# A change to a kernel

A Trainium2 kernel in raw Bass. Each change is traced through the code before it is run; then its result is given, and at the end why.

## The inputs

From the reference program:

~~~python
D_MODEL = 1024
BATCH = 1
SEQ = 512
DEPTH = 2
GRID_W = 64
CTX_LEN = 256
HEAD_DIM = 64
ROPE_BASE = 10000.0
NORM_EPS = 1e-6
BLOCK = 128
A_HEADS = 8
A_KV_HEADS = 2
A_GROUP = A_HEADS // A_KV_HEADS
A_WINDOW = 128
A_WIDTH = A_HEADS * HEAD_DIM
A_KV_WIDTH = A_KV_HEADS * HEAD_DIM
B_INNER = D_MODEL
B_HEAD_DIM = 64
B_HEADS = B_INNER // B_HEAD_DIM
B_GROUPS = 2
B_HPG = B_HEADS // B_GROUPS
B_STATE = 128
B_CONV = 5
B_CHUNK = 128
B_XBC = B_INNER + 2 * B_GROUPS * B_STATE
C_HEADS = D_MODEL // (2 * HEAD_DIM)
C_VDIM = 2 * HEAD_DIM
C_WIDTH = C_HEADS * C_VDIM
EVEN_SPLITS = (A_WIDTH, A_KV_WIDTH, A_KV_WIDTH, A_WIDTH, B_INNER, B_XBC, 2 * B_HEADS)
EVEN_IN = A_WIDTH + A_KV_WIDTH + A_KV_WIDTH + A_WIDTH + B_INNER + B_XBC + 2 * B_HEADS
EVEN_MIX = A_WIDTH + B_INNER
ODD_IN = 4 * C_WIDTH
N_EVEN = (DEPTH + 1) // 2
N_ODD = DEPTH // 2
kernel_name = 'hybrid_swa_ssd_diffattn_prefix_trunk'
~~~

The reference program's inputs, by name, type and shape:

~~~text
x: float32 [1, 512, 1024]
c: float32 [1, 1024]
ctx: float32 [1, 256, 1024]
c_ctx: float32 [1024]
mod_w: float32 [2, 1024, 3072]
mod_b: float32 [2, 3072]
norm_w: float32 [2, 1024]
ev_w_in: float32 [1, 1024, 3872]
ev_w_out: float32 [1, 1536, 1024]
ev_q_norm: float32 [1, 64]
ev_k_norm: float32 [1, 64]
ev_sink: float32 [1, 8]
ev_conv_w: float32 [1, 5, 1536]
ev_conv_b: float32 [1, 1536]
ev_dt_bias: float32 [1, 2, 16]
ev_a_log: float32 [1, 2, 16]
ev_d_skip: float32 [1, 16]
ev_ssm_norm: float32 [1, 1024]
od_w_in: float32 [1, 1024, 4096]
od_w_out: float32 [1, 1024, 1024]
od_q_norm: float32 [1, 64]
od_k_norm: float32 [1, 64]
od_lambda: float32 [1, 4, 64]
od_head_norm: float32 [1, 128]
~~~

## The kernel

This version passes the check below. Parts that the changes do not touch are left out, as marked.

~~~python
from contextlib import ExitStack
import math
import numpy as np
import concourse.bass as bass
from concourse import mybir
P = 128
D = 1024
KD = D // P
SEQ, CTX = 512, 256
NX, NC = SEQ // P, CTX // P
NT = NX + NC
TOK = SEQ + CTX
HD = 64
SLAB = 512
# ... lines 15 to 20 left out
A_W = A_HEADS * HD
# ... lines 22 to 36 left out
C_HEADS, C_V = 8, 128
LAMBDA_INIT = 0.8 - 0.6 * math.exp(-0.3)
SCALE = HD ** -0.5
# ... lines 40 to 47 left out
ROW_TAP, ROW_CONVB, ROW_SSM, ROW_HEAD = 0, TAPS * FT, TAPS * FT + FT, TAPS * FT + FT + KD
ROWS2 = ROW_HEAD + 1
SEGS = (("x", 0, SEQ, NX), ("c", SEQ, CTX, NC))
Z_PARTS = 4
def stages_layer0():
    st = [("params", 0), ("params", 1)]
# ... lines 54 to 66 left out
    fill = [("ga", f, s) for f in range(4) for s in range(2)]
# ... lines 68 to 88 left out
    fill = [("z", t, n) for n in range(2) for t in range(NT)]
# ... lines 90 to 96 left out
    fill = [part for z in fill for part in [("zpart",) + z[1:] + (j,) for j in range(Z_PARTS - 1)] + [z]]
# ... lines 98 to 100 left out
    for n in range(len(heads) + 3):
# ... lines 102 to 113 left out
        if not fill and after_z:
            st.append(after_z.pop(0))
            if after_z and after_z[0][0] in ("ytr", "ynorm"):
                st.append(after_z.pop(0))
    st += after_z + [("gatesum", 0)]
    st += [("out0", 0, t) for t in range(NT)]
    for t in range(NT):
        st += [("out0", 1, t)]
        if t < NT - 1:
            st += [("norm", 1, t)]
    return st
# ... lines 125 to 161 stand in the diff
def count_stages():
    seen, out = {}, {}
    for s in STAGES:
        seen[s[0]] = seen.get(s[0], 0) + 1
        out[s] = seen[s[0]]
    return out, seen
AT, TOTAL = count_stages()
assert len(AT) == len(STAGES)
# ... lines 170 to 176 stand in the diff
    kind = stage[0]
    if kind == "mod":
        return [stage]
    if kind == "xbc":
        return [("xbc", stage[1] // 4)]
    if kind in ("kvdt", "q", "ga"):
        return [(kind,)]
    if kind == "z":
        return [("z", stage[2])]
    if kind == "out0":
# ... lines 187 to 192 stand in the diff
    for _k in slabs_of(_s):
        if _k not in LAST_USE:
            SLABS.append(_k)
# ... lines 196 to 206 left out
FIRST_STEP = ((1, NT - 1), (0, NX))
# ... lines 208 to 219 left out
SC1 = ordinal(("sc1",))
HEADU = ordinal(("q", "k1", "q1"))
HEADN = {s: n - NT for s, n in HEADU.items()}
# ... lines 223 to 246 left out
def build(nc, ins, out):
# ... lines 248 to 252 left out
    with ExitStack() as ctx:
        def sb(name, width, dt=F32):
            return ctx.enter_context(nc.sbuf_tensor(name, [P, width], dt))[:, :]
        def sem(name):
            return ctx.enter_context(nc.semaphore(name))
        ps = ctx.enter_context(nc.psum_tensor("ps", [P, 8, 512], F32))[:, :, :]
        ring = sb("ring", RING * KD * SLAB)
        hT = sb("hT", KD * TOK).rearrange("p (k t) -> p k t", k=KD)
        xs_all = sb("xs_all", NT * D)
# ... lines 262 to 264 left out
        def carve(start, width):
            assert start + width <= POOL, (start, width)
            return pool_mem[:, start:start + width]
        consts = sb("consts", 5 * P)
        ones = sb("ones", P)
# ... lines 270 to 285 left out
        stat = sb("stat", 192)
        ident, le, ge, gt, lt = (consts[:, n * P:(n + 1) * P] for n in range(5))
# ... lines 288 to 315 left out
        qk_sq = carve(S0 + 1280, 640)
        rope_a, rope_b = carve(S0 + 1920, 640), carve(S0 + 2560, 640)
        rope_t = carve(S0 + 3200, 1024).rearrange("p (w a t d) -> p w a t d", w=2, a=2, t=NX)
        rope_raw = carve(3072, 512).rearrange("p (a t d) -> p a t d", a=2, t=NX)
# ... lines 320 to 322 left out
        gate_thz = carve(3584, 2 * 512).rearrange("p (r n) -> p r n", r=2)
        y_junk = carve(3584, D)
# ... lines 325 to 344 stand in the diff
        xs = xin
        x1 = xin
# ... lines 347 to 349 left out
        junk = hT.rearrange("p k t -> p (k t)")[:, 0:D]
        junk1 = carve(7680, D)
# ... lines 352 to 358 left out
        nmax, esink = stat[:, 148:156], stat[:, 156:164]
# ... lines 360 to 362 left out
        head_gain = stat[:, 184:185]
        neg_lam = stat[:, 185:186]
        slab_in = [sem(f"slab_in{n}") for n in range(RING)]
        unit_ready = sem("unit_ready")
        unit_done = [sem(f"unit_done{n}") for n in range(2)]
        const_in, row_in, bc_in, lam_in, rope_in, rope1_in = (sem(n) for n in (
            "const_in", "row_in", "bc_in", "lam_in", "rope_in", "rope1_in"))
        x_in_s = [sem(f"x_in{t}") for t in range(NT)]
        xres_in, gate_in, gate1_in = sem("xres_in"), sem("gate_in"), sem("gate1_in")
        mod_stored, mod_rows = sem("mod_stored"), sem("mod_rows")
        out_stored = sem("out_stored")
        edges_ready, tanh_c, silu_c_ready, cols_ready = (sem(n) for n in (
            "edges_ready", "tanh_c", "silu_c_ready", "cols_ready"))
        sq_ready, rstd_ready, xhat_ready = sem("sq_ready"), sem("rstd_ready"), sem("xhat_ready")
        conv_tanh, silu_ready, tr_ready, tr_done = (sem(n) for n in (
            "conv_tanh", "silu_ready", "tr_ready", "tr_done"))
        dt_exp, dt_dve, dta_ready = sem("dt_exp"), sem("dt_dve"), sem("dta_ready")
        xdt_ready, xw_ready, tri_ready = sem("xdt_ready"), sem("xw_ready"), sem("tri_ready")
        seg_ready, emat_ready, intra_ready = sem("seg_ready"), sem("emat_ready"), sem("intra_ready")
        seg_done = [sem(f"seg_done{n}") for n in range(2)]
        st_ready, st_done, h_ready, intra_done = (sem(n) for n in ("st_ready", "st_done", "h_ready", "intra_done"))
        trn_ready, trn_done = sem("trn_ready"), [sem(f"trn_done{n}") for n in range(2)]
        gate_tanh, head_sq, head_ss, head_rstd, qk_ready = (sem(n) for n in (
            "gate_tanh", "head_sq", "head_ss", "head_rstd", "qk_ready"))
        score_ready, nmax_ready, prob_ready, probn_ready, pt_ready, pt_done = (sem(n) for n in (
            "score_ready", "nmax_ready", "prob_ready", "probn_ready", "pt_ready", "pt_done"))
        gated_y, y_sq, y_rstd, y_ready, x1_ready = (sem(n) for n in (
            "gated_y", "y_sq", "y_rstd", "y_ready", "x1_ready"))
        gates_ready, pads_ready = sem("gates_ready"), sem("pads_ready")
        o_sq, o_rstd, o_ready, o_gated = sem("o_sq"), sem("o_rstd"), sem("o_ready"), sem("o_gated")
# ... lines 393 to 399 stand in the diff
            n = [0]
            def link(instr):
# ... lines 402 to 405 left out
        def wait_unit(eng, stage):
            eng.wait_ge(unit_ready, UNIT[stage] + 1)
        def wait_done(eng, stage):
            n = UNIT[stage]
            eng.wait_ge(unit_done[n % 2], n // 2 + 1)
        def wait_done_upto(eng, stage):
            n = UNIT[stage]
            for m in (n - 1, n):
                eng.wait_ge(unit_done[m % 2], m // 2 + 1)
        def bank_of(stage):
            return ps[:, UNIT[stage] % 2, :]
        def done_sem(stage):
            return unit_done[UNIT[stage] % 2]
        def pair(n):
            b = 2 + 2 * (n % 2)
            return ps[:, b:b + 2, :].rearrange("p b n -> p (b n)")
        pt_bank = ps[:, 6:8, :].rearrange("p b n -> p (b n)")
# ... lines 423 to 429 left out
        def slab_source(key):
# ... lines 431 to 446 left out
            first = {"q1": 0, "k1": D, "v1": 2 * D, "g1": 3 * D}[kind] + key[1] * SLAB
# ... lines 448 to 452 left out
        def _(sp):
# ... lines 454 to 493 left out
        def _(pe):
# ... lines 495 to 503 left out
            def slabs(stage):
                return [slab_landing(key) for key in slabs_of(stage)]
            def project(stage, width, lhs_of, rhs_of, count):
                bank = begin(stage)
                for k in range(count):
                    mm = pe.matmul(bank[:, 0:width], lhs_of(k), rhs_of(k), start=(k == 0), stop=(k == count - 1))
                mm.then_inc(unit_ready, 1)
            def token_major(stage, t, width=SLAB):
                (w,) = slabs(stage)
                project(stage, width, lambda k: hT[:, k, t * P:(t + 1) * P], lambda k: w[:, k, 0:width], KD)
# ... lines 514 to 518 left out
            def turn(stage, blocks):
                bank = begin(stage)
                for j, b in enumerate(blocks):
                    mm = pe.transpose(bank[:, j * P:(j + 1) * P], b, ident)
                mm.then_inc(unit_ready, 1)
# ... lines 524 to 526 left out
            for stage in STAGES:
# ... lines 528 to 664 left out
                elif kind in ("z", "zpart"):
                    t, unit = a[0], ("z",) + a[:2]
                    parted = ("zpart",) + a[:2] + (0,) in AT
                    part = (a[2] if kind == "zpart" else Z_PARTS - 1) if parted else 0
# ... lines 669 to 671 left out
                    for k in range(part * step, (part + 1) * step):
                        mm = pe.matmul(bank, hT[:, k, t * P:(t + 1) * P], w[:, k, :], start=(k == 0),
# ... lines 674 to 676 left out
                elif kind == "score":
# ... lines 678 to 684 left out
                    lhs, tiles = qT[:, i, t * P:(t + 1) * P], local_tiles(t)
                    bank = pair(n)
                    first = 512 - len(tiles) * P
# ... lines 688 to 697 left out
                elif kind == "ptr":
# ... lines 699 to 704 left out
                    for j in range(nb):
                        mm = pe.transpose(pt_bank[:, j * P:(j + 1) * P], prob[:, n % 2, (6 - nb + j) * P:(7 - nb + j) * P],
                                          ident)
                    mm.then_inc(pt_ready, 1)
                elif kind == "pv":
                    t, g = a
                    pe.wait_ge(pt_done, SCORE[("score", t, g, A_GROUP - 1)] + 1)
                    tiles = local_tiles(t) + [NX, NX + 1]
                    bank = begin(stage)
                    for j, kt in enumerate(tiles):
                        mm = pe.matmul(bank, vdup[:, kt, g, :, :], probT[:, j, :, :], start=(j == 0),
                                       stop=(j == len(tiles) - 1))
                    mm.then_inc(unit_ready, 1)
                elif kind == "ytr":
                    k, s = a
                    _, first, _, tiles = SEGS[s]
                    pe.wait_ge(y_ready, at("ynorm", first // P + tiles - 1))
                    turn(stage, [yacc[:, first // P + j, k * P:(k + 1) * P] for j in range(tiles)])
                elif kind == "out0":
# ... lines 724 to 727 left out
                    for k in range(KM):
                        if k % 6 == 0:
                            slab = slab_landing(("out0", n, k // 6))
                        src = gaT[:, k, :] if k < 4 else hT[:, k - 4, :]
                        mm = pe.matmul(bank, src[:, t * P:(t + 1) * P], slab[:, k % 6, :], start=(k == 0),
                                       stop=(k == KM - 1))
                    mm.then_inc(unit_ready, 1)
                elif kind in ("k1", "v1", "q1", "g1"):
                    if stage == ("k1", 0, 0):
                        wait_hT(1)
                    token_major(stage, a[1])
# ... lines 739 to 764 stand in the diff
                        pe.wait_ge(pt_done, len(SCORE))
                    else:
# ... lines 767 to 779 stand in the diff
                                       start=(j == 0), stop=(j == NT - 1))
                    mm.then_inc(unit_ready, 1)
# ... lines 782 to 791 stand in the diff
            V = nc.vector
            def ropes(src, groups, wtab, wrow, token_tile, ta, tb):
                v = src.rearrange("p (h d) -> p h d", d=HD)
                a = ta[:, 0:groups * HD].rearrange("p (h d) -> p h d", d=HD)
                if token_tile >= NX:
                    link(V.tensor_tensor(a, v, wrow.unsqueeze(1).to_broadcast([P, groups, HD]), ALU.mult))
                    return
                cos = wtab[:, 0, token_tile, :].unsqueeze(1).to_broadcast([P, groups, HD])
# ... lines 800 to 829 left out
            for stage in STAGES:
                kind, a = stage[0], stage[1:]
                if kind == "params":
                    wait_unit(dve, stage)
                    dst, count = ((vec1, ROWS1), (vec2, ROWS2))[a[0]]
# ... lines 835 to 972 left out
                elif kind == "state":
                    d, c = a
                    if stage + (0,) in STATEU:
                        first = a in FIRST_STEP
# ... lines 977 to 980 left out
                        for g in range(B_G):
                            n = STATEU[stage + (g,)]
                            dve.wait_ge(st_ready, n + 1)
                            part, src = hst[:, g * 512:(g + 1) * 512], ps[:, (4, 7)[n % 2], :]
                            if first:
                                V.tensor_copy(part, src).then_inc(st_done, 1)
                            else:
                                V.tensor_tensor(part, part, src, ALU.add).then_inc(st_done, 1)
                        dve.wait_ge(st_done, n + 1)
                        V.tensor_copy(stat[:, 186:187], ones[:, 0:1]).then_inc(h_ready, 1)
                elif kind == "ysum":
# ... lines 992 to 994 left out
                    part = yacc[:, c, g * 512:(g + 1) * 512]
                    if (d, c) in FIRST_STEP:
                        dve.wait_ge(xdt_ready, step + 1)
                        V.tensor_tensor(part, part, ps[:, 5 + g, :], ALU.add).then_inc(intra_done, 1)
                    else:
# ... lines 1000 to 1003 left out
                        link(V.tensor_tensor(part, part, y_in[:, g, :], ALU.add))
                elif kind == "ga":
                    f, s = a
                    _, first, count, _ = SEGS[s]
                    n = GATE[stage]
                    dve.wait_ge(gate_tanh, n + 1)
# ... lines 1010 to 1016 stand in the diff
                    if n == 0:
                        dve.wait_ge(rope_in, 16)
                        gain_tables(rope_t, rope_raw, qkw[:, 0:64], qkw[:, 64:128])
                        V.memset(kpad[HD:P, 0, :], 0.0)
                        V.memset(kpad[0:HD, 1, :], 0.0).then_inc(pads_ready, 1)
                    if stage == ("k1", 0, 0):
# ... lines 1023 to 1035 stand in the diff
                    V.tensor_reduce(ss_h[:, 0:groups], sq.rearrange("p (h d) -> p h d", d=HD), AXX, ALU.add
                                    ).then_inc(head_ss, 1)
                    if kind == "q":
                        buf, ta = qk[:, t % 2, :], rope_a
                        ropes(buf[:, 0:A_W], 8, rope_t[:, 0], qkw[:, 0:64], t, rope_a, rope_b)
# ... lines 1041 to 1047 stand in the diff
                    dve.wait_ge(head_rstd, n + 1)
                    if kind == "q":
                        for g in range(A_KV):
                            V.tensor_tensor(
                                buf[:, 0:A_W].rearrange("p (i g d) -> p g i d", g=A_KV, d=HD)[:, g, :, :],
                                ta[:, g * 256:(g + 1) * 256].rearrange("p (i d) -> p i d", d=HD),
                                rs_h[:, 4 * g:4 * g + 4].unsqueeze(2).to_broadcast([P, A_GROUP, HD]), ALU.mult)
                        buf, ta, first, groups = buf[:, A_W:640], ta[:, A_W:640], 8, 2
                    else:
                        first = 0
                    V.tensor_tensor(buf.rearrange("p (h d) -> p h d", d=HD),
                                    ta[:, 0:groups * HD].rearrange("p (h d) -> p h d", d=HD),
                                    rs_h[:, first:first + groups].unsqueeze(2).to_broadcast([P, groups, HD]), ALU.mult
                                    ).then_inc(qk_ready, 1)
                elif kind in ("score", "sc1"):
                    if kind == "score":
# ... lines 1064 to 1066 left out
                        first = 512 - len(local_tiles(t)) * P
# ... lines 1068 to 1079 left out
                elif kind == "pnorm":
                    t, g, i = a
                    n = SCORE[("score",) + a]
                    r, first = n % 8, 512 - len(local_tiles(t)) * P
# ... lines 1084 to 1097 left out
                elif kind == "z":
# ... lines 1099 to 1101 left out
                    V.scalar_tensor_tensor(out=zg, in0=gate_thz[:, n % 2, :], scalar=1.0, in1=bank_of(stage),
                                           op0=ALU.add, op1=ALU.mult).then_inc(done_sem(stage), 1)
                    wait_done(dve, stage)
                    part = yacc[:, t, n_ * SLAB:(n_ + 1) * SLAB]
                    V.tensor_tensor(part, part, zg, ALU.mult).then_inc(gated_y, 1)
# ... lines 1107 to 1111 left out
                elif kind == "ytr":
                    k, s = a
                    if s == 0:
                        wait_unit(dve, stage)
                        V.tensor_scalar(hT[:, k, 0:SEQ], bank_of(stage), vec2[:, ROW_SSM + k:ROW_SSM + k + 1], None,
                                        ALU.mult).then_inc(done_sem(stage), 1)
                elif kind == "gatesum":
                    layer = a[0]
                    if layer == 0:
                        dve.wait_ge(gate_in, 16 * 3)
                        link(V.tensor_tensor(gate_bc, gate_bc, gate_b.unsqueeze(1).to_broadcast([P, 2, D]), ALU.add))
# ... lines 1123 to 1131 stand in the diff
                    if kind == "out0":
# ... lines 1133 to 1144 stand in the diff
                    dve.wait_ge(gate_tanh, n + 1)
                    V.scalar_tensor_tensor(out=g1v[:, t, n_ * SLAB:(n_ + 1) * SLAB], in0=gate_th1, scalar=1.0,
                                           in1=bank_of(stage), op0=ALU.add, op1=ALU.mult
                                           ).then_inc(done_sem(stage), 1)
                elif kind == "comb1":
                    h, t = a
                    n = at(*stage) - 1
                    if n == 0:
                        dve.wait_ge(lam_exp, 1)
                        link(V.tensor_tensor(neg_lam, lam_e[:, 3:4], lam_e[:, 2:3], ALU.subtract))
                        link(V.tensor_scalar(neg_lam, neg_lam, -LAMBDA_INIT, None, ALU.add))
                    dve.wait_ge(prob1_ready, 2 * n + 2)
                    r = (2 * n) % 8
# ... lines 1158 to 1164 stand in the diff
                    h, t = a
                    dve.wait_ge(o_sq, at(*stage))
                    if h % 4 == 0:
                        wait_done(dve, ("g1", h // 4, t))
                    part = g1v[:, t, h * P:(h + 1) * P]
                    r = 2 * (at(*stage) - 1) % 8
                    V.scalar_tensor_tensor(out=part, in0=bank_of(stage)[:, 0:P], scalar=rinv[:, r:r + 1], in1=part,
                                           op0=ALU.mult, op1=ALU.mult).then_inc(done_sem(stage), 1)
                elif kind == "hnorm":
                    h = a[0]
                    dve.wait_ge(o_rstd, h + 1)
                    for tile in range(NX):
                        wait_done(dve, ("pv1", h, tile))
                    g3 = g1v[:, :, h * P:(h + 1) * P]
                    V.tensor_tensor(g3, g3, rs_o[:, h * NX:(h + 1) * NX].unsqueeze(2).to_broadcast([P, NX, P]),
                                    ALU.mult).then_inc(o_ready, 1)
                elif kind == "otr":
# ... lines 1182 to 1188 stand in the diff
            link = chained(act, act_chain)
            A = nc.scalar
            act.dma_start(slab_ap(SLABS[0]), slab_source(SLABS[0])).then_inc(slab_in[0], 16)
            for stage in STAGES:
                kind, a = stage[0], stage[1:]
                if kind == "params" and a[0] == 0:
                    wait_done(act, stage)
                    A.activation(silu_c, vec1[:, 0:16].rearrange("p (r k) -> p r k", r=2), ACT.Tanh, scale=0.5
                                 ).then_inc(tanh_c, 1)
                elif kind == "mod":
# ... lines 1199 to 1204 left out
                    A.copy(part_of(stage), bank_of(stage)).then_inc(done_sem(stage), 1)
# ... lines 1206 to 1231 left out
                elif kind == "trn":
                    layer, k, s = a
                    n = TRN[stage]
                    if n % 2 == 1:
                        _, first, count, _ = SEGS[s]
# ... lines 1237 to 1239 left out
                        for i in range(k, k + 1 + s):
                            last = A.activation(hT[:, i, first:first + count],
                                                bank[:, (i - k) * count:(i - k + 1) * count], ACT.Identity,
                                                scale=gain_cols[:, 8 * s + i:8 * s + i + 1],
                                                bias=mod_cols[:, 16 * s + i:16 * s + i + 1])
# ... lines 1245 to 1281 left out
                elif kind == "seg":
# ... lines 1283 to 1286 left out
                    A.activation(emat[:, n % 3, :], ps[:, 2 + u % 2, :], ACT.Exp).then_inc(seg_done[u % 2], 1)
                elif kind in ("ga", "z", "g1"):
                    n = GATE[stage]
                    count = SEGS[a[1]][2] if kind == "ga" else SLAB
                    wait_unit(act, stage)
                    dst = {"ga": gate_th[:, 0:count], "z": gate_thz[:, n % 2, :], "g1": gate_th1}[kind]
                    back = 2 if kind == "z" else 1
                    if n >= back:
                        wait_done_upto(act, GATES[n - back])
                    if n == 0:
                        act.wait_ge(silu_ready, at("silu", 7))
                    A.activation(dst, bank_of(stage)[:, 0:count], ACT.Tanh, scale=0.5).then_inc(gate_tanh, 1)
                elif kind in ("q", "k1", "q1"):
                    n = HEADU[stage]
                    t = a[-1]
                    wait_unit(act, stage)
                    if kind == "q":
                        if t >= 2:
                            act.wait_ge(tr_ready, TR[("qtr", t - 2)] + 1)
                        buf, sq = qk[:, t % 2, :], qk_sq
# ... lines 1307 to 1319 stand in the diff
                    if t == 0:
                        act.wait_ge(pads_ready, 1)
                    act.wait_ge(tr_ready, TR[stage] + 1)
                    src = pair(TR[stage])
                    at_ = slice(t * P, (t + 1) * P)
                    A.copy(qT[:, :, at_], src[:, 0:512].rearrange("p (i t) -> p i t", i=4))
                    A.copy(kpad[0:HD, 0, at_], src[0:HD, 512:640])
                    A.copy(kpad[HD:P, 1, at_], src[HD:P, 512:640]).then_inc(tr_done, 1)
                elif kind == "expo":
                    t, g, i = a
                    n = SCORE[("score",) + a]
                    r, h, first = n % 8, 4 * g + i, 512 - len(local_tiles(t)) * P
                    act.wait_ge(nmax_ready, n + 1)
                    A.activation(esink[:, r:r + 1], sink[:, h:h + 1], ACT.Exp, bias=nmax[:, r:r + 1])
                    A.activation(prob[:, n % 2, first:768], pair(n)[:, first:768], ACT.Exp, bias=nmax[:, r:r + 1],
                                 scale=SCALE, accum_out=rsum[:, r:r + 1]).then_inc(prob_ready, 1)
# ... lines 1336 to 1352 left out
                elif kind == "ytr":
                    k, s = a
                    if s == 1:
                        wait_unit(act, stage)
                        A.activation(hT[:, k, SEQ:TOK], bank_of(stage)[:, 0:CTX], ACT.Copy,
                                     scale=vec2[:, ROW_SSM + k:ROW_SSM + k + 1]).then_inc(done_sem(stage), 1)
# ... lines 1359 to 1364 left out
                elif kind == "gates":
                    layer = a[0]
                    act.wait_ge(mod_stored, 16 * len(MOD_STORE))
                    if layer == 0:
# ... lines 1369 to 1371 left out
                        act.dma_start(rope_raw.rearrange("p a t d -> p (a t d)"), ins["rope"]).then_inc(rope_in, 16)
                        for r in range(2):
                            act.dma_start(gate_bc[:, r, :], mod_dram[0, r, 2 * D:3 * D].partition_broadcast(P)
                                          ).then_inc(gate_in, 16)
# ... lines 1376 to 1382 stand in the diff
                                      ).then_inc(gate1_in, 16)
                elif kind in ("hq", "hk"):
                    h = a[0]
# ... lines 1386 to 1399 stand in the diff
                        act.wait_ge(lam_ready, 1)
                        A.activation(lam_e[:, 2:4], lam_e[:, 0:2], ACT.Exp).then_inc(lam_exp, 1)
                    wait_unit(act, stage)
# ... lines 1403 to 1418 stand in the diff
                    act.wait_ge(pt1_ready, n + 1)
                    if n >= 1:
                        wait_unit(act, PV1S[n - 1])
                    A.copy(probT1, pt_bank[:, 0:TOK].rearrange("p (b t) -> p b t", b=NT)).then_inc(pt1_done, 1)
                elif kind == "pv1":
                    h, t = a
                    wait_unit(act, stage)
                    if at(*stage) > 1:
                        act.wait_ge(o_sq, at(*stage) - 1)
                    r = 2 * (at(*stage) - 1) % 8
                    A.activation(le, bank_of(stage)[:, 0:P], ACT.Square, scale=rinv[:, r:r + 1],
                                 accum_out=ss_o[:, h * NX + t:h * NX + t + 1]).then_inc(o_sq, 1)
                elif kind == "otr":
# ... lines 1432 to 1438 stand in the diff
                    act.dma_start(lam_p, ins["od_lambda"][0].rearrange("a d -> (a d)").partition_broadcast(P)
                                  ).then_inc(lam_in, 16)
        @block.gpsimd
        def _(pool):
# ... lines 1443 to 1454 left out
            def inverse_root(dst, src, count):
                link(G.tensor_scalar(dst, src, 1.0 / count, EPS, ALU.mult, ALU.add))
                return G.tensor_tensor(dst, dst, neg_half[:, 0:dst.shape[1]], ALU.pow)
            for stage in STAGES:
                kind, a = stage[0], stage[1:]
                if kind == "norm":
# ... lines 1461 to 1468 stand in the diff
                        pool.wait_ge(qk_ready, n)
                    inverse_root(rs_h[:, 0:groups], ss_h[:, 0:groups], HD).then_inc(head_rstd, 1)
# ... lines 1471 to 1474 left out
                elif kind == "hnorm":
                    h = a[0]
                    pool.wait_ge(o_sq, at("pv1", h, NX - 1))
                    inverse_root(rs_o[:, h * NX:(h + 1) * NX], ss_o[:, h * NX:(h + 1) * NX], C_V).then_inc(o_rstd, 1)
# ... lines 1479 to 1503 left out
                elif kind == "seg":
# ... lines 1505 to 1508 left out
                    first = d * 96 + c * 16 + 4 * q
# ... lines 1510 to 1533 left out
~~~

## The check

Each version is built for the chip and then run in the instruction-level simulator with its race detector on. The run must end, and the outputs must be finite and agree with the reference within bounds. A version can fail by a data race, a semaphore race, a deadlock, NaN or inf, wrong values, a read of memory that it has not written, or a refusal by the build. The simulator fills memory that was never written with NaN and refuses most reads of bytes that still belong to an earlier tile. The race detector takes semaphore waits and drains, with what follows from them, as order. Queue order serves between TensorE's matmuls and transposes, except in the row-tile case below; on another engine it does not order a compute instruction's write after an earlier compute instruction's read, whatever the distance. It also counts as data races, when nothing orders them, two engines on one PSUM bank and 32-partition quadrant, reads included; two matmuls from different row tiles of one tiling mode into one bank and quadrant; and two Pool instructions in which different Q7 cores both read or both write the same 16 partitions, the cores being counted from each operand's start partition. A wait on an engine's compute instruction covers its earlier compute instructions. Most reads of SBUF or PSUM bytes last written under another tensor's name are refused, padding included.

## Change 1, to the kernel above

~~~diff
--- before.py
+++ after.py
@@ -125,37 +125,52 @@
 def stages_layer1():
     st = [("trn", 1, k, 0) for k in range(4)] + [("norm", 1, NT - 1)]
     st += [("trn", 1, k, 0) for k in range(4, KD)] + [("trn", 1, k, 1) for k in range(0, KD, 2)]
-    st += [("k1", n, t) for n in range(2) for t in range(NT)]
-    st += [("v1", n, t) for n in range(2) for t in range(NT)]
-    st += [("q1", n, t) for n in range(2) for t in range(NX)]
-    fill = [("g1", n, t) for n in range(2) for t in range(NX)]
+    for kind, tiles in (("k1", NT), ("q1", NX), ("v1", NT)):
+        for t in range(tiles):
+            st += [(kind, 0, t)] + ([("rope", kind, 0, t)] if kind != "v1" else [])
+    fill = [("g1", 0, 0)] + [u for t in range(1, 4) for u in (("g1", 0, t), ("k1", 1, t - 1))]
+    fill += [("k1", 1, t) for t in range(3, NT)]
+    fill += [("q1", 1, t) for t in range(NX)] + [("v1", 1, t) for t in range(NT)]
+    gate_fill = [("g1", 1, t) for t in range(NX)]
+    early_out = [("out1a", n, t) for n in range(2) for t in range(NX)]
     work = [(h, t) for h in range(C_HEADS) for t in range(NX)]
-    late = []
+    late, ropes = [], []
     st += [("hk", 0, 1), ("hq", 0), ("hk", 0, 0)]
-    for n in range(len(work) + 2):
+    for n in range(len(work) + 1):
         if n < len(work):
-            st.append(("sc1",) + work[n] + (0,))
-        if n >= 2:
-            st.append(("ptr1",) + work[n - 2])
+            st += [("sc1",) + work[n] + (c,) for c in range(2)]
+        if n >= 1:
+            st.append(("ptr1",) + work[n - 1])
         if n < len(work):
             h, t = work[n]
-            st.append(("sc1", h, t, 1))
+            st.append(("exp1", h, t))
             if t == NX - 1 and h < C_HEADS - 1:
                 st += [("hk", h + 1, 1), ("hq", h + 1), ("hk", h + 1, 0)]
-            st.append(("exp1", h, t))
-        if 1 <= n <= len(work):
-            st.append(("comb1",) + work[n - 1])
-        if fill and (n < 4 or n % 2 == 0):
-            st.append(fill.pop(0))
-        if n >= 2:
-            st.append(("pv1",) + work[n - 2])
-            if late and not fill:
-                st.append(late.pop(0))
-            if work[n - 2][1] == NX - 1:
-                late += [("hnorm", work[n - 2][0]), ("otr", work[n - 2][0])]
-            if work[n - 2] == (C_HEADS - 1, 1):
-                st.append(("gates", 1))
-    st += late + [("gatesum", 1)]
+                if h + 1 == 3:
+                    st.append(("gates", 1))
+            st += ropes
+            ropes = []
+            st.append(("comb1", h, t))
+        now = []
+        if n < 16:
+            now = [fill.pop(0) for _ in range(1 + (n in (1, 2, 3, 9)))]
+        elif n < 20:
+            now = [gate_fill.pop(0)]
+        elif early_out and n % 3 != 2:
+            now = [early_out.pop(0)] if len(early_out) > 2 else []
+        st += now
+        ropes += [("rope",) + u for u in now if u[0] in ("k1", "q1")]
+        if n >= 1:
+            st.append(("pv1",) + work[n - 1])
+            if work[n - 1][1] == NX - 1:
+                late += [("hnorm", work[n - 1][0]), ("otr", work[n - 1][0])]
+        if n == 16:
+            st.append(("gatesum", 1))
+        if n >= 12 and n < len(work):
+            for _ in range(2):
+                if late:
+                    st.append(late.pop(0))
+    st += late[:1] + early_out + late[1:]
     st += [("out1", n, t) for n in range(2) for t in range(NX)]
     return st
 STAGES = stages_layer0() + stages_layer1()
@@ -170,7 +185,7 @@
 def at(*stage):
     return AT[stage]
 UNIT_STAGES = ("params", "mod", "modsum", "modcol", "xbc", "kvdt", "dt", "q", "ga", "z", "pv", "ytr", "out0",
-               "k1", "v1", "q1", "g1", "hq", "hk", "pv1", "otr", "out1")
+               "k1", "v1", "q1", "g1", "hq", "hk", "pv1", "otr", "out1a", "out1")
 UNITS = [s for s in STAGES if s[0] in UNIT_STAGES]
 UNIT = {s: n for n, s in enumerate(UNITS)}
 def slabs_of(stage):
@@ -187,6 +202,8 @@
         return [("out0", stage[1], 0), ("out0", stage[1], 1)]
     if kind in ("k1", "v1", "q1", "g1", "out1"):
         return [(kind, stage[1])]
+    if kind == "out1a":
+        return [("out1", stage[1])]
     return []
 SLABS, LAST_USE = [], {}
 for _s in UNITS:
@@ -325,20 +342,20 @@
         gate_bc = carve(0, 2 * D).rearrange("p (s n) -> p s n", s=2)
         gate_b = carve(2048, D)
         res_tmp = carve(S0, 2 * 512).rearrange("p (r n) -> p r n", r=2)
-        k1v = carve(0, NT * D).rearrange("p (t n) -> p t n", t=NT)
-        q1v = carve(6144, NX * D).rearrange("p (t n) -> p t n", t=NX)
+        k1v = carve(0, NT * D).rearrange("p (n t c) -> p n t c", n=2, t=NT)
+        q1v = carve(6144, NX * D).rearrange("p (n t c) -> p n t c", n=2, t=NX)
+        oT = [carve(first + j * SEQ, SEQ) for first, count in ((6144, 4), (D, 2), (8192, 2)) for j in range(count)]
         g1v = carve(10240, NX * D).rearrange("p (t n) -> p t n", t=NX)
         L1 = 14336
-        qpad = carve(L1, 2 * SEQ).rearrange("p (c t) -> p c t", c=2)
+        qT1 = carve(L1, SEQ)
         kT1 = carve(L1 + 1024, TOK)
         probT1 = carve(L1 + 1792, 768).rearrange("p (b t) -> p b t", b=NT)
-        sq1 = carve(L1 + 2560, 512)
+        sq1 = [carve(L1 + 2560, 512), carve(L1 + 512, 512)]
         rope_a1, rope_b1 = carve(L1 + 3072, 512), carve(L1 + 3584, 512)
         rope_t1 = carve(L1 + 4096, 1024).rearrange("p (w a t d) -> p w a t d", w=2, a=2, t=NX)
         rope_raw1 = carve(0, 512).rearrange("p (a t d) -> p a t d", a=2, t=NX)
         gate_th1 = xs_all[:, NX * D + 1536:NX * D + 2048]
-        prob1 = [m.rearrange("p (c n) -> p c n", c=2)
-                 for m in (xs_all[:, NX * D:NX * D + 1536], carve(L1 + 2560, 1536))]
+        prob1 = xs_all[:, NX * D:NX * D + 1536].rearrange("p (c n) -> p c n", c=2)
         gate_bc1, gate_b1 = carve(0, D), carve(D, D)
         res_tmp1 = carve(2 * D, 2 * 512).rearrange("p (r n) -> p r n", r=2)
         xin = xs_all.rearrange("p (t n) -> p t n", t=NT)
@@ -393,7 +410,7 @@
         sc_ready, nmax1, prob1_ready, a_ready, pt1_ready, pt1_done = (sem(n) for n in (
             "sc_ready", "nmax1", "prob1_ready", "a_ready", "pt1_ready", "pt1_done"))
         lam_ready, lam_exp = sem("lam_ready"), sem("lam_exp")
-        out_ready = sem("out_ready")
+        out_ready, early_ready = sem("out_ready"), sem("early_ready")
         dve_chain, act_chain, pool_chain = sem("dve_chain"), sem("act_chain"), sem("pool_chain")
         pool_start = sem("pool_start")
         def chained(eng, chain):
@@ -739,26 +756,32 @@
                 elif kind == "hq":
                     h = a[0]
                     pe.wait_ge(qk_ready, NT + HEADN[("q1", h // 4, NX - 1)] + 1)
-                    turn(stage, [q1v[:, t, h * P:(h + 1) * P] for t in range(NX)])
+                    turn(stage, [q1v[:, h // 4, t, h % 4 * P:(h % 4 + 1) * P] for t in range(NX)])
                 elif kind == "hk":
                     h, s = a
-                    pe.wait_ge(qk_ready, NT + HEADN[("k1", 1, NT - 1)] + 1)
-                    turn(stage, [k1v[:, t, h * P:(h + 1) * P] for t in (range(NX) if s == 0 else range(NX, NT))])
+                    pe.wait_ge(qk_ready, NT + HEADN[("k1", h // 4, NT - 1)] + 1)
+                    turn(stage, [k1v[:, h // 4, t, h % 4 * P:(h % 4 + 1) * P]
+                                 for t in (range(NX) if s == 0 else range(NX, NT))])
                 elif kind == "sc1":
                     h, t, c = a
                     n = SC1[stage]
+                    if c == 1:
+                        continue
                     if n == 0:
                         pe.wait_ge(prob_ready, len(SCORE))
-                    if n >= 2:
-                        pe.wait_ge(prob1_ready, n - 1)
-                    if (t, c) == (0, 0):
+                    else:
+                        pe.wait_ge(prob1_ready, n)
+                    if t == 0:
                         wait_done(pe, ("hq", h))
                         wait_done(pe, ("hk", h, 0))
                         wait_done(pe, ("hk", h, 1))
                     for lo, hi in ((0, 512), (512, TOK)):
-                        mm = pe.matmul(pair(n)[:, lo:hi], qpad[:, c, t * P:(t + 1) * P], kT1[:, lo:hi],
-                                       start=True, stop=True)
-                    mm.then_inc(sc_ready, 1)
+                        for comp in range(2):
+                            half = slice(comp * HD, (comp + 1) * HD)
+                            mm = pe.matmul(pair(n + comp)[:, lo:hi], qT1[half, t * P:(t + 1) * P], kT1[half, lo:hi],
+                                           start=True, stop=True)
+                            if hi == TOK:
+                                mm.then_inc(sc_ready, 1)
                 elif kind == "ptr1":
                     n = at(*stage) - 1
                     if n == 0:
@@ -767,13 +790,14 @@
                         pe.wait_ge(pt1_done, n)
                     pe.wait_ge(a_ready, n + 1)
                     for j in range(NT):
-                        mm = pe.transpose(pt_bank[:, j * P:(j + 1) * P], prob1[(n + 1) % 2][:, 0, j * P:(j + 1) * P], ident)
+                        mm = pe.transpose(pt_bank[:, j * P:(j + 1) * P], prob1[:, 0, j * P:(j + 1) * P], ident)
                     mm.then_inc(pt1_ready, 1)
                 elif kind == "pv1":
                     h, t = a
                     pe.wait_ge(pt1_done, at(*stage))
-                    if stage == ("pv1", 0, 0):
-                        wait_done_upto(pe, ("v1", 1, NT - 1))
+                    if t == 0 and h % 4 == 0:
+                        for tile in range(NT):
+                            wait_done(pe, ("v1", h // 4, tile))
                     bank = begin(stage)
                     for j in range(NT):
                         mm = pe.matmul(bank[:, 0:P], probT1[:, j, :], v1v[:, j, h * P:(h + 1) * P],
@@ -782,10 +806,14 @@
                 elif kind == "otr":
                     pe.wait_ge(o_ready, a[0] + 1)
                     turn(stage, [g1v[:, t, a[0] * P:(a[0] + 1) * P] for t in range(NX)])
-                elif kind == "out1":
+                elif kind in ("out1a", "out1"):
+                    first = 0 if kind == "out1a" else C_HEADS // 2
                     if a == (0, 0):
-                        wait_done_upto(pe, ("otr", C_HEADS - 1))
-                    token_major(stage, a[1])
+                        for h in range(first, first + C_HEADS // 2):
+                            wait_done(pe, ("otr", h))
+                    (w,) = slabs(stage)
+                    project(stage, SLAB, lambda k: oT[first + k][:, a[1] * P:(a[1] + 1) * P],
+                            lambda k: w[:, first + k, :], C_HEADS // 2)
         @block.vector
         def _(dve):
             link = chained(dve, dve_chain)
@@ -1010,7 +1038,9 @@
                     V.scalar_tensor_tensor(out=gaT[:, f, first:first + count], in0=gate_th[:, 0:count],
                                            scalar=1.0, in1=bank_of(stage)[:, 0:count], op0=ALU.add, op1=ALU.mult
                                            ).then_inc(done_sem(stage), 1)
-                elif kind in ("q", "k1", "q1"):
+                elif kind in ("q", "rope"):
+                    if kind == "rope":
+                        stage, kind, a = a, a[0], a[1:]
                     n = HEADU[stage]
                     groups = 10 if kind == "q" else 8
                     t = a[-1]
@@ -1023,13 +1053,12 @@
                         dve.wait_ge(rope1_in, 16)
                         dve.wait_ge(x1_ready, 2 * NT)
                         gain_tables(rope_t1, rope_raw1, qkw[:, 128:192], qkw[:, 192:256])
-                        V.memset(qpad[HD:P, 0, :], 0.0)
-                        V.memset(qpad[0:HD, 1, :], 0.0).then_inc(pads_ready, 1)
+                        V.tensor_copy(stat[:, 186:187], ones[:, 0:1]).then_inc(pads_ready, 1)
                         dve.wait_ge(lam_in, 16)
                         l4 = lam_p.rearrange("p (a b d) -> p a b d", a=2, b=2)
                         link(V.tensor_tensor(l4[:, :, 0, :], l4[:, :, 0, :], l4[:, :, 1, :], ALU.mult))
                         V.tensor_reduce(lam_e[:, 0:2], l4[:, :, 0, :], AXX, ALU.add).then_inc(lam_ready, 1)
-                    sq = (qk_sq if kind == "q" else sq1)[:, 0:groups * HD]
+                    sq = (qk_sq if kind == "q" else sq1[n % 2])[:, 0:groups * HD]
                     if n >= 1:
                         dve.wait_ge(qk_ready, n)
                     dve.wait_ge(head_sq, n + 1)
@@ -1041,7 +1070,7 @@
                         ropes(buf[:, A_W:640], 2, rope_t[:, 1], qkw[:, 64:128], t, rope_a[:, A_W:640],
                               rope_b[:, A_W:640])
                     else:
-                        buf = (k1v if kind == "k1" else q1v)[:, t, a[0] * SLAB:(a[0] + 1) * SLAB]
+                        buf = (k1v if kind == "k1" else q1v)[:, a[0], t, :]
                         w = 1 if kind == "k1" else 0
                         ta = rope_a1
                         ropes(buf, 8, rope_t1[:, w], qkw[:, 128 + 64 * w:192 + 64 * w], t, rope_a1, rope_b1)
@@ -1123,9 +1152,10 @@
                     else:
                         dve.wait_ge(gate1_in, 16 * 2)
                         link(V.tensor_tensor(gate_bc1, gate_bc1, gate_b1, ALU.add))
-                elif kind in ("out0", "out1"):
+                elif kind in ("out0", "out1a", "out1"):
                     n, t = a
                     u = at(*stage) - 1
+                    told = {"out0": x1_ready, "out1a": early_ready, "out1": out_ready}[kind]
                     if stage == ("out0", 0, 0):
                         dve.wait_ge(xres_in, 16 * NT)
                     wait_unit(dve, stage)
@@ -1133,12 +1163,14 @@
                         tmp, gate = res_tmp[:, u % 2, :], gate_bc[:, 0 if t < NX else 1, n * SLAB:(n + 1) * SLAB]
                     else:
                         tmp, gate = res_tmp1[:, u % 2, :], gate_bc1[:, n * SLAB:(n + 1) * SLAB]
+                    if stage == ("out1", 0, 0):
+                        dve.wait_ge(early_ready, 2 * NX)
                     if u >= 2:
-                        dve.wait_ge(x1_ready if kind == "out0" else out_ready, u - 1)
+                        dve.wait_ge(told, u - 1)
                     V.tensor_tensor(tmp, bank_of(stage), gate, ALU.mult).then_inc(done_sem(stage), 1)
                     wait_done(dve, stage)
                     part = x1[:, t, n * SLAB:(n + 1) * SLAB]
-                    V.tensor_tensor(part, part, tmp, ALU.add).then_inc(x1_ready if kind == "out0" else out_ready, 1)
+                    V.tensor_tensor(part, part, tmp, ALU.add).then_inc(told, 1)
                 elif kind == "g1":
                     n_, t = a
                     n = GATE[stage]
@@ -1158,7 +1190,7 @@
                     link(V.reciprocal(rinv[:, r:r + 2], rsum[:, r:r + 2]))
                     link(V.scalar_tensor_tensor(out=rinv[:, r + 1:r + 2], in0=rinv[:, r + 1:r + 2], scalar=neg_lam,
                                                 in1=rsum[:, r:r + 1], op0=ALU.mult, op1=ALU.mult))
-                    p0, p1 = (prob1[(n + 1) % 2][:, c, :] for c in range(2))
+                    p0, p1 = (prob1[:, c, :] for c in range(2))
                     V.scalar_tensor_tensor(out=p0, in0=p1, scalar=rinv[:, r + 1:r + 2], in1=p0,
                                            op0=ALU.mult, op1=ALU.add).then_inc(a_ready, 1)
                 elif kind == "pv1":
@@ -1182,7 +1214,7 @@
                     h = a[0]
                     if h % 2 == 0:
                         wait_unit(dve, stage)
-                        V.tensor_scalar(hT[:, h, 0:SEQ], bank_of(stage), head_gain, None, ALU.mult
+                        V.tensor_scalar(oT[h], bank_of(stage), head_gain, None, ALU.mult
                                         ).then_inc(done_sem(stage), 1)
         @block.scalar
         def _(act):
@@ -1307,13 +1339,14 @@
                         link(A.copy(buf[:, A_W:640], kraw[:, t, :]))
                         A.copy(buf[:, 0:A_W], bank_of(stage)).then_inc(done_sem(stage), 1)
                     else:
-                        buf, sq = (k1v if kind == "k1" else q1v)[:, t, a[0] * SLAB:(a[0] + 1) * SLAB], sq1
+                        buf, sq = (k1v if kind == "k1" else q1v)[:, a[0], t, :], sq1[n % 2]
                         if stage == ("k1", 0, 0):
                             act.wait_ge(pads_ready, 2)
                         A.copy(buf, bank_of(stage)).then_inc(done_sem(stage), 1)
                     wait_done(act, stage)
-                    if n >= 1:
-                        act.wait_ge(head_ss, n)
+                    back = 2 if n > NT else 1
+                    if n >= back:
+                        act.wait_ge(head_ss, n - back + 1)
                     A.activation(sq, buf, ACT.Square).then_inc(head_sq, 1)
                 elif kind == "qtr":
                     t = a[0]
@@ -1376,7 +1409,7 @@
                         act.dma_start(gate_b, ins["mod_b"][0, 2 * D:3 * D].partition_broadcast(P)
                                       ).then_inc(gate_in, 16)
                     else:
-                        wait_unit(act, ("hk", C_HEADS - 1, 0))
+                        wait_unit(act, ("hk", 3, 0))
                         act.dma_start(gate_bc1, mod_dram[1, 0, 2 * D:3 * D].partition_broadcast(P)
                                       ).then_inc(gate1_in, 16)
                         act.dma_start(gate_b1, ins["mod_b"][1, 2 * D:3 * D].partition_broadcast(P)
@@ -1386,14 +1419,13 @@
                     wait_unit(act, stage)
                     bank = bank_of(stage)
                     if kind == "hq":
-                        if h == 0:
-                            act.wait_ge(pads_ready, 2)
-                        else:
+                        if h >= 1:
                             act.wait_ge(sc_ready, SC1[("sc1", h - 1, NX - 1, 1)] + 1)
-                        A.copy(qpad[0:HD, 0, :], bank[0:HD, :])
-                        A.copy(qpad[HD:P, 1, :], bank[HD:P, :]).then_inc(done_sem(stage), 1)
+                        A.copy(qT1, bank).then_inc(done_sem(stage), 1)
                     else:
                         lo, hi = ((0, SEQ), (SEQ, TOK))[a[1]]
+                        if h >= 1:
+                            act.wait_ge(sc_ready, SC1[("sc1", h - 1, NX - 1, 1)] + 1)
                         A.copy(kT1[:, lo:hi], bank[:, 0:hi - lo]).then_inc(done_sem(stage), 1)
                 elif kind == "v1":
                     if a == (0, 0):
@@ -1403,16 +1435,13 @@
                     A.copy(v1v[:, a[1], a[0] * SLAB:(a[0] + 1) * SLAB], bank_of(stage)).then_inc(done_sem(stage), 1)
                 elif kind == "exp1":
                     h, t = a
-                    place = prob1[at(*stage) % 2]
                     for c in range(2):
                         n = SC1[("sc1", h, t, c)]
                         r = n % 8
                         act.wait_ge(nmax1, n + 1)
-                        if n < 4:
-                            act.wait_ge(qk_ready, len(HEADU))
-                        else:
-                            act.wait_ge(pt1_ready, n // 2 - 1)
-                        A.activation(place[:, c, :], pair(n)[:, 0:TOK], ACT.Exp, bias=nmax[:, r:r + 1],
+                        if n >= 2:
+                            act.wait_ge(pt1_ready, n // 2)
+                        A.activation(prob1[:, c, :], pair(n)[:, 0:TOK], ACT.Exp, bias=nmax[:, r:r + 1],
                                      scale=SCALE, accum_out=rsum[:, r:r + 1]).then_inc(prob1_ready, 1)
                 elif kind == "ptr1":
                     n = at(*stage) - 1
@@ -1432,7 +1461,7 @@
                     h = a[0]
                     if h % 2 == 1:
                         wait_unit(act, stage)
-                        A.activation(hT[:, h, 0:SEQ], bank_of(stage), ACT.Copy, scale=head_gain
+                        A.activation(oT[h], bank_of(stage), ACT.Copy, scale=head_gain
                                      ).then_inc(done_sem(stage), 1)
                 if stage == ("norm", 1, NT - 1):
                     act.dma_start(rope_raw1.rearrange("p a t d -> p (a t d)"), ins["rope"]).then_inc(rope1_in, 16)
@@ -1461,8 +1490,8 @@
                     n = a[0] * NT + a[1]
                     pool.wait_ge(sq_ready, at(*stage))
                     inverse_root(rs_x[:, n:n + 1], ss_x[:, n:n + 1], D).then_inc(rstd_ready, 1)
-                elif kind in ("q", "k1", "q1"):
-                    n = HEADU[stage]
+                elif kind in ("q", "rope"):
+                    n = HEADU[a if kind == "rope" else stage]
                     groups = 10 if kind == "q" else 8
                     pool.wait_ge(head_ss, n + 1)
                     if n >= 1:
~~~

### Trace

1. The hunks in order.
- `stages_layer1`: new order. ("rope", ...) splits off from k1/q1, sc1 c=0 and c=1 are adjacent, ptr1/pv1 lag falls from 2 to 1, and "out1a" is added.
- `UNIT_STAGES` and `slabs_of`: "out1a" becomes a unit that shares the out1 slabs.
- Carves: k1v and q1v become half-major. oT, qT1 and a two-slot sq1 are new, and prob1 is single.
- Semaphore `early_ready` is added.
- PE: half-major hq/hk, row-half sc1, single prob1, new v1 waits, and out1a/out1 with four k-steps each.
- DVE: rope takes the k1/q1 body, and out1a, comb1 and otr change.
- ACT: sq1[n % 2], head_ss waits, gates, hq/hk, exp1 and otr. Pool: rope.

2. Schedule, run by hand. `fill` has 1+6+3+4+6 = 20 units, and 16 trips plus four extras at n=1,2,3,9 pop exactly 20.
- n=0 gives g1(0,0). n=1 gives g1(0,1), k1(1,0). n=6 gives k1(1,5). n=9 gives q1(1,2), q1(1,3). n=10..15 give v1(1,0..5), and n=16..19 give g1(1,0..3).
- out1a pops at n=21,22,24,25,27,28, and two remain for the tail.
- `late`: heads 0, 1, 2 go at n=12,13,14, and head 3 at n=16. Head 7 is added at n=32, leaving [hnorm7, otr7], so the tail is hnorm7, two out1a, otr7, out1. No stage is lost or doubled.

3. Does rope keep HEADU's count? `stage, kind, a = a, a[0], a[1:]` evaluates its right side with the old a, giving stage ("k1",0,0) and a=(0,0). Ropes leave in unit order, so `dve.wait_ge(qk_ready, n)` counts correctly. Units popped at n=9 are roped at n=10. Pool uses `HEADU[a if kind == "rope" else stage]`, the same n.

4. sq1. n=6 (first k1) uses slot 0 with back=1 and head_ss≥6. n=7 uses slot 1 and n=8 slot 0 with head_ss≥7, so unit 6 has been reduced. For q1(1,3), ACT needs the reduction of q1(1,1), whose rope stands earlier in trip 9; no cycle. Slot 1 is L1+512..L1+1024, between qT1 (ending L1+512) and kT1 (starting L1+1024).

5. rope_raw1 (0..512) lies under k1v half 0, t=0. ACT's first copy waits `act.wait_ge(pads_ready, 2)`. The second increment sits on the tensor_copy after `gain_tables`, which covers those reads. DVE reaches it without needing head_sq, so there is no circle. That wait also follows `x1_ready, 2 * NT`, which protects old pool bytes.

6. sc1: can two row tiles hit one bank? n is even at c=0, so comp 0 writes pair(n), banks 2 and 3, and comp 1 writes banks 4 and 5. The halves never share a bank, on any trip. Operands qT1[half] and kT1[half] both start at partition 0 or both at 64, legal row positions, with outputs of 512 and 256 columns inside one bank each. All 128 rows are written by hq/hk before the `wait_done` at t==0.

7. sc_ready gets two increments from different row tiles. Could comp 1's arrive first? The Trainium skill's TensorE page says matmuls start and end in program order, also when tiles run concurrently. Comp 0's last matmul is issued first, so n+1 means comp 0 is complete. `SC1[...(h-1, NX-1, 1)] + 1` needs both, so overwriting qT1 and kT1 is safe. DVE's sc1 body is left out.

8. Single prob1 and PSUM reuse. Trip 1: PE waits prob1_ready≥2, so both exps have read their banks, and nmax came before them. exp1 with n=2 waits pt1_ready≥1, after the transposes of work 0; those follow a_ready, so comb1's read of p1 is finished too. Middle trip n=32 waits 16, and the last, n=62, waits 31. PE reaches ptr1(n-1) before anything requiring exp1(n), and a_ready≥n comes from the previous comb1. ACT's probT1 copy waits for `PV1S[n - 1]`, issued a trip earlier. This closes without a cycle.

9. v1 and g1. pv1(0,0) waits all v1(0,·). pv1(4,0), at n=17, waits v1(1,·), done by n=15. pv1(4,t) comes at n=17+t against g1(1,t) at n=16+t, and DVE keeps `wait_done(dve, ("g1", h // 4, t))`.

10. Gate DMAs over 0..2048 overlay k1v half 0 (0..3072). `act.wait_unit` on hk(3,0), at n=11, follows the last read of half 0, since heads 0..3 alone use it. PE had itself waited on qk_ready, which carries DVE's accesses. Heads 4..7 read from 3072 up.

11. oT. oT[0..3] at 6144..8192 is q1v half 0, last read by hq(3) at n=11; otr0 is at n=12 and waits its PE unit. oT[4..5] at 1024..2048 is gate_b1, read by gatesum at n=16. That add goes through `link`, whose body is left out but which the code uses between dependent DVE ops. otr4 comes at n=20, after o_ready from later DVE instructions, so ACT's oT[5] is ordered by the PE chain. oT[6..7] at 8192..9216 is q1v half 1, last read by hq(7) at n=27; otr6 is at n=28. No overlap is live.

12. out1a. At n=21 PE waits otr 0..3, the last issued at n=16. res_tmp1 (2048..3072) is free of hk reads. u restarts at 0 for out1, and `dve.wait_ge(early_ready, 2 * NX)` = 8 equals the eight increments, covering both the tmp reuse and the first addition into x1. Within each kind, u≥2 waits `told, u - 1`. out1 uses oT[4+k] and slab rows 4+k: all eight k-terms are summed once.

13. Slabs. Order of first use is k1 0, q1 0, v1 0, g1 0, k1 1, q1 1, v1 1, g1 1, out1 0, out1 1. The last uses of the two slabs before any given one precede its first use: g1 0 ends at n=3 and q1 1 starts at n=7. The out1 slabs stay until the end, with nothing loaded after them. The loader lines are left out.

14. hT is no longer written in layer 1, so v1 and g1 reading it until n=19 is safe. prob1 in xs_all tiles 4 and 5 is written only after scores, hence after the norm and trn chain. x1 tiles 0..3 are elsewhere.

15. Weighing: no printed line yields a fault. The riskiest new access is the row-tiled score pair, with separate banks by `pair(n + comp)` and counts made sound by in-order matmul completion; next is oT over gate_b1, closed by gatesum standing before otr4. The remaining doubt is the detector's treatment of increments across row tiles, and the unseen DVE score and loader lines. The forecast is a pass.

Verdict before the run: it passes the check (chance of passing: 77 in 100).

### Result

The version passed the check. It also gave the right result on a Trainium2 chip.

## Why change 1 passed

A near version deadlocked:

~~~text
DeadlockException: Deadlock detected!
simulate(): machine quiescent with 7 timeline(s) still parked — deadlock:
  Core 0: PE waits for ACT, ACT waits for PE.
  Core 0: PE is stuck at I-2804 (EventSemaphore, just before kernel.py:801): unit_done0 (Sem104) is 74 and must be >= 97. ACT I-7467 (TensorCopy, kernel.py:1427) would add 1, but comes 18 instructions after I-7439, where ACT is stuck; 48 more instructions would add to it.
  Core 0: ACT is stuck at I-7439 (Activation, kernel.py:1456): unit_ready (Sem103) is 147 and must be >= 148. PE I-2810 (Matmult, kernel.py:801) would add 1, but comes 6 instructions after I-2804, where PE is stuck; 98 more instructions would add to it.
[cut]
~~~

From that version to this one (the hunks that bear on the fault; 5 others are left out):

~~~diff
--- before.py
+++ after.py
@@ -344,5 +345,5 @@
         k1v = carve(0, NT * D).rearrange("p (n t c) -> p n t c", n=2, t=NT)
         q1v = carve(6144, NX * D).rearrange("p (n t c) -> p n t c", n=2, t=NX)
-        oT = carve(6144, C_HEADS * SEQ).rearrange("p (h t) -> p h t", h=C_HEADS)
+        oT = [carve(first + j * SEQ, SEQ) for first, count in ((6144, 4), (D, 2), (8192, 2)) for j in range(count)]
         g1v = carve(10240, NX * D).rearrange("p (t n) -> p t n", t=NX)
         L1 = 14336
@@ -795,6 +796,7 @@
                     h, t = a
                     pe.wait_ge(pt1_done, at(*stage))
-                    if stage == ("pv1", 0, 0):
-                        wait_done_upto(pe, ("v1", 1, NT - 1))
+                    if t == 0 and h % 4 == 0:
+                        for tile in range(NT):
+                            wait_done(pe, ("v1", h // 4, tile))
                     bank = begin(stage)
                     for j in range(NT):
~~~

The most fragile place is the first `pv1`. The new order puts `pv1(0,0)` in trip 1, but `v1(1,5)` only in trip 15. The passing version waits `wait_done(pe, ("v1", h // 4, tile))` for each tile, so `pv1(0,0)` asks only for half 0, issued before the loop. `pv1(4,0)`, in trip 17, asks for half 1.

The near version kept `wait_done_upto(pe, ("v1", 1, NT - 1))` at `pv1(0,0)`. The message fits. Needing `unit_ready` 148 makes `pv1(0,0)` unit 147, and 74 on `unit_done0` covers even units 0 to 146. In the passing version's order, from `pv1(0,0)` through `v1(1,5)` there are 14 `pv1`, 17 fill units, 12 `hq`/`hk` and 3 `otr`, 46 in all, so `v1(1,5)` stands 45 units after `pv1(0,0)`. The near version's schedule is not printed and may differ by a unit. A wait for 97 on `unit_done0` is for unit 192, 45 units after 147, and `wait_done_upto` waits for the named unit and the one before it, so unit 192 is `v1(1,5)` or the unit just before it. I-2810 is the sixth `pv1` matmul, which ACT's Square awaits. PE is thus waiting for work behind itself. The deciding rule, that a queue cannot pass a wait on its own later work, follows from the code and the message.

The contiguous `oT` of the near version would also have let `otr` of head 4, trip 20, overwrite half 1 of `q1v` before `hq` of heads 6 and 7 read it. That is not run; the split `oT` list avoids it.

The trace in hindsight. Step 9 decided it: it places both halves of `v1` before the `pv1` that waits for them, though step 15 ranks other risks higher.

Step 13 is false: "The last uses of the two slabs before any given one precede its first use". `k1` half 1 starts in trip 1 while `g1` half 0 runs to trip 3; out1 slab 1 also starts before slab 0's last use.

Step 14 is false: "hT is no longer written in layer 1". The layer-1 `trn` stages write it; only `otr` moved to `oT`.

Steps 7, 11 and 13 rested on left-out lines: the `sc1` body on DVE, `link`, the loader. The pass settles step 15's doubt about increments across row tiles for the simulator; the chip run gave the right result separately.

To carry over. When units are spread through a pipelined loop, recheck every wait that names the last unit of a group: none may name a unit that needs work behind that wait on the waiting engine's queue.
